# Expert phase: how the gather of the next item's token rows is ordered against the tensor engine's transposes of the current rows

A Trainium2 kernel in raw Bass, reviewed for correctness before it was run.

## The reference

~~~python
import jax, jax.numpy as jnp
from jax import lax
import numpy as np
D_MODEL = 1024
BATCH = 1
SEQ = 1024
DEPTH = 1
HEAD_DIM = 64
N_Q_HEADS = D_MODEL // HEAD_DIM
N_KV_HEADS = max(1, N_Q_HEADS // 8)
GROUP = N_Q_HEADS // N_KV_HEADS
WINDOW = 128
ATTN_BLOCK = 128
ROPE_THETA = 500000.0
ROPE_DIM = HEAD_DIM // 4
Q_WIDTH = N_Q_HEADS * HEAD_DIM
KV_WIDTH = N_KV_HEADS * HEAD_DIM
NEG_INF = -1e30
POOL_WINDOWS = (2, 4, 8, 16)
N_POOL_GROUPS = len(POOL_WINDOWS)
POOL_WIDTH = D_MODEL // 2
POOL_GROUP_WIDTH = POOL_WIDTH // N_POOL_GROUPS
IN_WIDTH = Q_WIDTH + 2 * KV_WIDTH + POOL_WIDTH + 2 * D_MODEL
N_EXPERTS = 32
TOP_K = 4
D_FF = D_MODEL
SWIGLU_ALPHA = 1.702
SWIGLU_LIMIT = 7.0
MOE_BLOCK = 128
RMS_EPS = 1e-5
kernel_name = "hybrid_gated_swa_pool_moe"
def rmsnorm(x, g):
    xf = x.astype(jnp.float32)
    y = xf * lax.rsqrt(jnp.mean(xf * xf, axis=-1, keepdims=True) + RMS_EPS)
    return (y * g.astype(jnp.float32)).astype(x.dtype)
def partial_rope(t, positions):
    half = ROPE_DIM // 2
    inv_freq = jnp.power(jnp.float32(ROPE_THETA), -jnp.arange(half, dtype=jnp.float32) * (2.0 / ROPE_DIM))
    ang = positions.astype(jnp.float32)[..., None] * inv_freq
    cos = jnp.cos(ang)[:, :, None, :]
    sin = jnp.sin(ang)[:, :, None, :]
    tr = t[..., :ROPE_DIM].astype(jnp.float32)
    t1, t2 = tr[..., :half], tr[..., half:]
    rot = jnp.concatenate([t1 * cos - t2 * sin, t2 * cos + t1 * sin], axis=-1).astype(t.dtype)
    return jnp.concatenate([rot, t[..., ROPE_DIM:]], axis=-1)
def sliding_window_gqa(q, k, v, sinks):
    B, S = q.shape[0], q.shape[1]
    NB = S // ATTN_BLOCK
    qb = q.reshape(B, NB, ATTN_BLOCK, N_KV_HEADS, GROUP, HEAD_DIM)
    def band(t):
        tb = t.reshape(B, NB, ATTN_BLOCK, N_KV_HEADS, HEAD_DIM)
        prev = jnp.concatenate([jnp.zeros_like(tb[:, :1]), tb[:, :-1]], axis=1)
        return jnp.concatenate([prev, tb], axis=2)
    kb, vb = band(k), band(v)
    scores = jnp.einsum('bnqhgd,bnkhd->bnhgqk', qb, kb,
                        preferred_element_type=jnp.float32) * (HEAD_DIM ** -0.5)
    qi = jnp.arange(ATTN_BLOCK)[:, None]
    kj = jnp.arange(2 * ATTN_BLOCK)[None, :]
    dist = qi + ATTN_BLOCK - kj
    blk = jnp.arange(NB)[:, None, None]
    valid = (dist >= 0) & (dist < WINDOW) & (blk * ATTN_BLOCK + kj[None] - ATTN_BLOCK >= 0)
    scores = jnp.where(valid[None, :, None, None], scores, NEG_INF)
    sink = jnp.broadcast_to(sinks.astype(jnp.float32).reshape(1, 1, N_KV_HEADS, GROUP, 1, 1),
                            scores.shape[:-1] + (1,))
    probs = jax.nn.softmax(jnp.concatenate([scores, sink], axis=-1), axis=-1)[..., :-1]
    out = jnp.einsum('bnhgqk,bnkhd->bnqhgd', probs.astype(v.dtype), vb)
    return out.reshape(B, S, Q_WIDTH)
def multiscale_causal_pool(u, pool_w, pool_scale):
    B, S = u.shape[0], u.shape[1]
    uf = u.astype(jnp.float32)
    cs0 = jnp.pad(jnp.cumsum(uf, axis=1), ((0, 0), (1, 0), (0, 0)))
    outs = []
    for g, w in enumerate(POOL_WINDOWS):
        sl = slice(g * POOL_GROUP_WIDTH, (g + 1) * POOL_GROUP_WIDTH)
        c = cs0[:, :, sl]
        lower = jnp.pad(c, ((0, 0), (w - 1, 0), (0, 0)))[:, :S]
        total = c[:, 1:] - lower
        count = jnp.minimum(jnp.arange(1, S + 1), w).astype(jnp.float32)[None, :, None]
        outs.append(total / count - uf[:, :, sl])
    pooled = jnp.stack(outs, axis=2)
    mixed = jnp.einsum('bsgc,gcd->bsgd', pooled, pool_w.astype(jnp.float32))
    return (mixed.reshape(B, S, POOL_WIDTH) * pool_scale.astype(jnp.float32)).astype(u.dtype)
def clamped_swiglu(u):
    glu, lin = u[..., :D_FF], u[..., D_FF:]
    glu = jnp.minimum(glu, SWIGLU_LIMIT)
    lin = jnp.clip(lin, -SWIGLU_LIMIT, SWIGLU_LIMIT)
    return glu * jax.nn.sigmoid(SWIGLU_ALPHA * glu) * (lin + 1.0)
def moe_ffn(h, w_router, b_router, w_up, b_up, w_down, b_down):
    T, D = h.shape
    logits = (h @ w_router + b_router).astype(jnp.float32)
    top_vals, top_idx = lax.top_k(logits, TOP_K)
    gates = jax.nn.softmax(top_vals, axis=-1)
    A = T * TOP_K
    e_flat = top_idx.reshape(A).astype(jnp.int32)
    tok_flat = jnp.arange(A, dtype=jnp.int32) // TOP_K
    g_flat = gates.reshape(A)
    order = jnp.argsort(e_flat)
    e_sorted = e_flat[order]
    counts = jnp.bincount(e_flat, length=N_EXPERTS).astype(jnp.int32)
    padded = (counts + MOE_BLOCK - 1) // MOE_BLOCK * MOE_BLOCK
    start = jnp.cumsum(counts) - counts
    pend = jnp.cumsum(padded)
    pstart = pend - padded
    dest = pstart[e_sorted] + jnp.arange(A, dtype=jnp.int32) - start[e_sorted]
    n_slots = (A + MOE_BLOCK - 1) // MOE_BLOCK * MOE_BLOCK + N_EXPERTS * MOE_BLOCK
    n_blocks = n_slots // MOE_BLOCK
    slot_tok = jnp.full((n_slots,), T, jnp.int32).at[dest].set(tok_flat[order])
    slot_gate = jnp.zeros((n_slots,), jnp.float32).at[dest].set(g_flat[order])
    blk_expert = jnp.minimum(
        jnp.searchsorted(pend, jnp.arange(n_blocks, dtype=jnp.int32) * MOE_BLOCK, side='right'),
        N_EXPERTS - 1).astype(jnp.int32)
    h_pad = jnp.concatenate([h, jnp.zeros((1, D), h.dtype)], axis=0)
    xs = h_pad[slot_tok].reshape(n_blocks, MOE_BLOCK, D)
    def expert_block(args):
        xb, e = args
        u = xb @ w_up[e] + b_up[e]
        return clamped_swiglu(u) @ w_down[e] + b_down[e]
    ys = lax.map(expert_block, (xs, blk_expert)).reshape(n_slots, D)
    out = jnp.zeros((T + 1, D), jnp.float32).at[slot_tok].add(
        ys.astype(jnp.float32) * slot_gate[:, None])[:T]
    return out.astype(h.dtype)
def setup_inputs(seed: int = 0) -> dict:
    key = jax.random.key(seed)
    ks = jax.random.split(key, 20)
    L, D = DEPTH, D_MODEL
    nrm = jax.random.normal
    return {
        "x": nrm(ks[0], (BATCH, SEQ, D), jnp.float32),
        "positions": jnp.broadcast_to(jnp.arange(SEQ, dtype=jnp.int32), (BATCH, SEQ)),
        "norm1_g": 1.0 + 0.05 * nrm(ks[1], (L, D), jnp.float32),
        "w_in": nrm(ks[2], (L, D, IN_WIDTH), jnp.float32) * D ** -0.5,
        "b_in": 0.02 * nrm(ks[3], (L, IN_WIDTH), jnp.float32),
        "attn_sinks": nrm(ks[4], (L, N_Q_HEADS), jnp.float32),
        "w_attn_br": nrm(ks[5], (L, Q_WIDTH, D), jnp.float32) * Q_WIDTH ** -0.5,
        "pool_w": nrm(ks[6], (L, N_POOL_GROUPS, POOL_GROUP_WIDTH, POOL_GROUP_WIDTH), jnp.float32) * POOL_GROUP_WIDTH ** -0.5,
        "pool_scale": 1.0 + 0.1 * nrm(ks[7], (L, POOL_WIDTH), jnp.float32),
        "w_pool_br": nrm(ks[8], (L, POOL_WIDTH, D), jnp.float32) * POOL_WIDTH ** -0.5,
        "w_out": nrm(ks[9], (L, D, D), jnp.float32) * D ** -0.5,
        "norm2_g": 1.0 + 0.05 * nrm(ks[10], (L, D), jnp.float32),
        "w_router": nrm(ks[11], (L, D, N_EXPERTS), jnp.float32) * D ** -0.5,
        "b_router": 0.01 * nrm(ks[12], (L, N_EXPERTS), jnp.float32),
        "w_up": nrm(ks[13], (L, N_EXPERTS, D, 2 * D_FF), jnp.float32) * D ** -0.5,
        "b_up": 0.02 * nrm(ks[14], (L, N_EXPERTS, 2 * D_FF), jnp.float32),
        "w_down": nrm(ks[15], (L, N_EXPERTS, D_FF, D), jnp.float32) * D_FF ** -0.5,
        "b_down": 0.02 * nrm(ks[16], (L, N_EXPERTS, D), jnp.float32),
        "normf_g": 1.0 + 0.05 * nrm(ks[17], (D,), jnp.float32),
    }
def reference(x, positions, norm1_g, w_in, b_in, attn_sinks, w_attn_br, pool_w, pool_scale,
              w_pool_br, w_out, norm2_g, w_router, b_router, w_up, b_up, w_down, b_down, normf_g):
    B, S, D = x.shape
    o_q = Q_WIDTH
    o_k = o_q + KV_WIDTH
    o_v = o_k + KV_WIDTH
    o_p = o_v + POOL_WIDTH
    o_ga = o_p + D_MODEL
    for l in range(DEPTH):
        h = rmsnorm(x, norm1_g[l])
        proj = jnp.einsum('bsd,de->bse', h, w_in[l]) + b_in[l]
        q = proj[..., :o_q].reshape(B, S, N_Q_HEADS, HEAD_DIM)
        k = proj[..., o_q:o_k].reshape(B, S, N_KV_HEADS, HEAD_DIM)
        v = proj[..., o_k:o_v].reshape(B, S, N_KV_HEADS, HEAD_DIM)
        u_pool = proj[..., o_v:o_p]
        g_attn = jax.nn.sigmoid(proj[..., o_p:o_ga].astype(jnp.float32))
        g_pool = jax.nn.sigmoid(proj[..., o_ga:].astype(jnp.float32))
        q = partial_rope(q, positions)
        k = partial_rope(k, positions)
        y_attn = sliding_window_gqa(q, k, v, attn_sinks[l]) @ w_attn_br[l]
        y_pool = multiscale_causal_pool(u_pool, pool_w[l], pool_scale[l]) @ w_pool_br[l]
        merged = (g_attn * y_attn.astype(jnp.float32) + g_pool * y_pool.astype(jnp.float32)).astype(x.dtype)
        x = x + merged @ w_out[l]
        h2 = rmsnorm(x, norm2_g[l]).reshape(B * S, D)
        x = x + moe_ffn(h2, w_router[l], b_router[l], w_up[l], b_up[l], w_down[l], b_down[l]).reshape(B, S, D)
    return rmsnorm(x, normf_g)
_drawn_inputs = setup_inputs
def setup_inputs(seed=0):
    import zlib
    import numpy as np
    out = dict(_drawn_inputs(seed))
    spreads = {}
    factors = {'attn_sinks': 4.491, 'b_up': 5.541, 'b_down': 6.387}
    for name, (base, spread) in spreads.items():
        noise = np.random.default_rng([zlib.crc32(name.encode()), seed]).standard_normal(out[name].shape)
        drawn = base * np.exp(spread * noise) if base else spread * noise
        out[name] = __import__('jax').numpy.asarray(drawn.astype(out[name].dtype))
    for name, factor in factors.items():
        out[name] = (out[name] * factor).astype(out[name].dtype)
    return out
~~~

## The kernel before

This version deadlocked:

~~~text
DeadlockException: Deadlock detected!
simulate(): machine quiescent with 32 timeline(s) still parked — deadlock:
  core 0 I-6879: parked on SemWait { wait: SyncWait { sync_type: semaphore, id: 184, ant_name: Some("xt_ready"), wait_mode: sem_ge_reg, wait_value: None, wait_reg: Some("Activation_tmp_6876") }, receive_overhead_ns: 8 }
  core 0 I-6881: parked on DeviceAcquire { device: Engine { engine: Activation, component: WAIT_STAGE }, role: OTHER, parts: DeviceParts { mask: 65535, mode: 0 } }
  core 0 I-7028: parked on SemWait { wait: SyncWait { sync_type: semaphore, id: 191, ant_name: Some("y_ready"), wait_mode: sem_ge_reg, wait_value: None, wait_reg: Some("DVE_tmp_7025") }, receive_overhead_ns: 7 }
  core 0 I-7029: parked on DeviceAcquire { device: Engine { engine: DVE, component: WAIT_STAGE }, role: OTHER, parts: DeviceParts { mask: 65535, mode: 0 } }
  core 0 I-7031: parked on DeviceAcquire { device: Engine { engine: DVE, component: WAIT_STAGE }, role: OTHER, parts: DeviceParts { mask: 65535, mode: 0 } }
  core 0 I-7255: parked on DeviceAcquire { device: Engine { engine: PE, component: WAIT_STAGE }, role: OTHER, parts: DeviceParts { mask: 65535, mode: 0 } }
  core 0 I-7255: parked on SemWait { wait: SyncWait { sync_type: semaphore, id: 180, ant_name: Some("gathered"), wait_mode: sem_ge_reg, wait_value: None, wait_reg: Some("PE_tmp_7252") }, receive_overhead_ns: 29 }
[cut]
~~~

Parts that the change does not touch are left out, as marked.

~~~python
from contextlib import ExitStack
import numpy as np
import concourse.bass as bass
from concourse import mybir
F32 = mybir.dt.float32
F32R = mybir.dt.float32r
I32 = mybir.dt.int32
U32 = mybir.dt.uint32
ALU = mybir.AluOpType
ACT = mybir.ActivationFunctionType
AX_X = mybir.AxisListType.X
P = 128
D = 1024
SEQ = 1024
KT = D // P
HALF = 512
TT = HALF // P
HEADS, KVH, HD = 16, 2, 64
ROPE_DIM, ROPE_THETA = HD // 4, 500000.0
PW = D // 2
POOL_WINDOWS = (2, 4, 8, 16)
NG = len(POOL_WINDOWS)
HIST = 16
O_K = HEADS * HD
O_V = O_K + KVH * HD
O_U = O_V + KVH * HD
O_GA = O_U + PW
O_GP = O_GA + D
E, TOPK, DFF = 32, 4, 1024
EPS = 1e-5
ALPHA, LIMIT = 1.702, 7.0
NEG = -1e30
ITEM = 152
SUB = ITEM // 2
ROUNDS = -(-SEQ // ITEM)
SLOTS_PER_EXPERT = ROUNDS * ITEM
NCODES = SEQ * TOPK
MAX_ITEMS = E + NCODES // ITEM
ITEM_ROW = 64
FREE_CODE = 1 << 20
RAW = 4
SPLIT = 2
SLOT = 2048
PROJ_SLOTS = 8
GATE0 = PROJ_SLOTS
OUT0 = GATE0 + 2 * KT
MIX_SLOTS = OUT0 + 4
SPLITS = PROJ_SLOTS + KT
TILES = ["k0", "k1", "v"] + [f"q{i}" for i in range(8)] + [f"u{i}" for i in range(4)]
ROPED = [0, 1] + list(range(3, 11))
UNITS = TT * HEADS // 2
B_Q, B_U, B_GA, B_GP, B_PS, NB = 2, 10, 14, 22, 30, 34
UP_SLOTS, DOWN_SLOTS = 8, 4
ITEM_SLOTS = UP_SLOTS + DOWN_SLOTS
# ... lines 55 to 104 left out
N_CONSTS = 22
MIX_VECTOR_STEPS = 170
MIX_POOL_STEPS = 22
def decoder_layer(nc, x, positions, norm1_g, w_in, b_in, attn_sinks, w_attn_br, pool_w, pool_scale,
# ... lines 109 to 114 left out
    x2_dram = nc.dram_tensor("x2_rows", [SEQ, D], F32, kind="Internal").ap()
    h2_dram = nc.dram_tensor("h2_rows", [SEQ, D], F32, kind="Internal").ap()
    y_dram = nc.dram_tensor("y_rows", [NCODES, D], F32, kind="Internal").ap()
    slot_dram = nc.dram_tensor("slot_entries", [E * SLOTS_PER_EXPERT, 2], I32, kind="Internal").ap()
    item_dram = nc.dram_tensor("item_entries", [ITEM_ROW, 2], I32, kind="Internal").ap()
    with ExitStack() as whole:
        def sb(name, shape, dt=F32, scope=whole):
            return scope.enter_context(nc.sbuf_tensor(name, shape, dt))
        ps = whole.enter_context(nc.psum_tensor("banks", [P, 8, 512], F32))
# ... lines 124 to 139 left out
def mixer(nc, scope, keep, x_rows, positions, norm1_g, w_in, b_in, attn_sinks, w_attn, pool_w,
          pool_scale, w_pool, w_o, norm2_g, w_router, b_router, c_ident, c_before, c_swap, c_masks,
          c_freq, c_fix, x2_dram, h2_dram, slot_dram, item_dram):
    def sb(name, shape, dt=F32):
        return scope.enter_context(nc.sbuf_tensor(name, shape, dt))
    def sem(name):
        return scope.enter_context(nc.semaphore(name))
# ... lines 147 to 195 left out
    NX = (ROUNDS - 1) * E
# ... lines 197 to 207 left out
    hi_done, lo_done = sem("hi_done"), sem("lo_done")
    xt_ready, h_hi_done, h_lo_done = sem("xt_ready"), sem("h_hi_done"), sem("h_lo_done")
    proj_ready, proj_evac, v_evac = sem("proj_ready"), sem("proj_evac"), sem("v_evac")
    rope_ready, rope_done = sem("rope_ready"), sem("rope_done")
# ... lines 212 to 222 left out
    NPE = len(TILES) - 1
    evac_no = {ti: sum(t != "v" for t in TILES[:ti + 1]) for ti in range(len(TILES))}
    tile_slot = {0: 0, 1: 0, 2: 1, **{3 + i: 2 + i // 2 for i in range(8)}, **{11 + i: 6 + i // 2 for i in range(4)}}
    slot_last = {s: max(t for t, at in tile_slot.items() if at == s) for s in range(PROJ_SLOTS)}
# ... lines 227 to 253 left out
    for s in range(MIX_SLOTS):
        per_half[s % RAW] += 16 * len(loads[s])
        arrived[s] = per_half[s % RAW]
    split_slots = list(range(PROJ_SLOTS)) + [GATE0 + 2 * m for m in range(KT)]
# ... lines 258 to 285 left out
    def hi_part(act, hf, si):
        s = split_slots[si]
        raw_arrived(act, hf, s)
        if si >= SPLIT:
            if si - SPLIT < PROJ_SLOTS:
                act.wait_ge(proj_ready, hf * len(TILES) + slot_last[si - SPLIT] + 1)
            else:
                act.wait_ge(gate_mm, hf * 2 * KT + 2 * (si - SPLIT - PROJ_SLOTS) + 2)
# ... lines 294 to 302 left out
    def _(act):
# ... lines 304 to 315 left out
        consts.append((bias_rows[B_PS:NB, :], pool_scale[0, :].rearrange("(r c) -> r c", c=P)))
        assert len(consts) == N_CONSTS
        for to, src in consts:
            act.dma_start(to, src).then_inc(const_loaded, 16)
# ... lines 320 to 331 left out
        for hf in range(2):
# ... lines 333 to 338 left out
            for kt in range(KT):
                act.wait_ge(xt_ready, hf * 2 * KT + kt + 1)
                nc.scalar.activation(h_hi[:, kt, :], ps[:, kt % 2, :], ACT.Copy).then_inc(h_hi_done, 1)
            for ti, name in enumerate(TILES):
                act.wait_ge(proj_ready, hf * len(TILES) + ti + 1)
                if name != "v":
                    kind, i = name[0], int(name[1:])
# ... lines 346 to 381 left out
            for kt in range(KT):
                act.wait_ge(xt_ready, hf * 2 * KT + KT + kt + 1)
                nc.scalar.activation(q[:, kt, :], ps[:, kt % 2, :], ACT.Copy).then_inc(h2t_evac, 1)
            for t in range(TT):
# ... lines 386 to 388 left out
    def _(pe):
# ... lines 390 to 393 left out
        def transposes(hf, second):
            for kt in range(KT):
# ... lines 396 to 405 left out
                for t in range(TT):
                    ins = nc.tensor.transpose(ps[:, kt % 2, P * t:P * t + P], rows[:, t, P * kt:P * kt + P], ident[:])
                ins.then_inc(xt_ready, 1)
        def three_pass(to, pairs):
            n = len(pairs)
            for i, (whi, wlo, mhi, mlo) in enumerate(pairs):
                nc.tensor.matmul(to, whi, mhi, start=i == 0, stop=False)
                nc.tensor.matmul(to, whi, mlo, start=False, stop=False)
                ins = nc.tensor.matmul(to, wlo, mhi, start=False, stop=i == n - 1)
            return ins
        for hf in range(2):
            transposes(hf, 0)
            pe.wait_ge(h_lo_done, hf * KT + KT)
            def rope(ri):
# ... lines 420 to 422 left out
                if ri >= 2:
                    pe.wait_ge(rope_done, hf * len(ROPED) + ri - 1)
                nc.tensor.matmul(ps[:, 2 + ri % 2, :], swap[:], src, start=True, stop=True).then_inc(rope_ready, 1)
            roped = 0
            for ti, name in enumerate(TILES):
# ... lines 428 to 446 left out
                ins.then_inc(proj_ready, 1)
                while roped < len(ROPED) and ROPED[roped] < ti:
                    rope(roped)
                    roped += 1
            pe.wait_ge(rope_done, hf * len(ROPED) + len(ROPED))
            pe.wait_ge(v_evac, hf + 1)
            pe.wait_ge(proj_evac, hf * NPE + NPE)
            for n in range(UNITS + 3):
                if n < UNITS:
# ... lines 456 to 458 left out
                    for hh in range(2):
                        at = slice(64 * hh, 64 * hh + 64)
                        ins = nc.tensor.matmul(ps[:, (4, 0)[n % 2] + hh, 0:256], q[at, p, P * b:P * b + P],
                                               k[at, p // 4, P * b:P * b + 2 * P], start=True, stop=True)
                    ins.then_inc(scored, 1)
                if 2 <= n < UNITS + 2:
# ... lines 465 to 488 left out
            for g in range(NG):
                nc.tensor.matmul(ps[:, (0, 1, 4, 5)[g], :], pool_mix[:, g, :], pooled[:, g, :], start=True, stop=True).then_inc(mix_ready, 1)
            pe.wait_ge(mix_evac, hf * NG + NG)
            pe.wait_ge(o_evac, hf * UNITS + UNITS)
# ... lines 493 to 529 left out
            for t in range(TT):
                pe.wait_ge(chosen_done, hf * TT + t + 1)
                nc.tensor.matmul(ps[:, 3, 0:E], before[:], chosen[:], start=True, stop=True)
                nc.tensor.matmul(ps[:, 3, E:2 * E], ones[:], chosen[:], start=True, stop=True).then_inc(rank_ready, 1)
    @block.gpsimd
    def _(pool):
        pool.memset(ones[:], 1.0)
        pool.iota(e_row[:], pattern=[[1, E]], base=0, channel_multiplier=0, allow_small_or_imprecise_dtypes=True)
        pool.iota(base[:], pattern=[[SLOTS_PER_EXPERT, E]], base=0, channel_multiplier=0, allow_small_or_imprecise_dtypes=True)
        pool.iota(part1[:], pattern=[[0, 1]], base=1, channel_multiplier=1, allow_small_or_imprecise_dtypes=True)
        pool.iota(first_i[:, 0:1], pattern=[[0, 1]], base=0, channel_multiplier=1)
        pool.iota(first_i[:, 1:2], pattern=[[0, 1]], base=0, channel_multiplier=SLOTS_PER_EXPERT)
# ... lines 542 to 553 left out
        for hf in range(2):
# ... lines 555 to 557 left out
            pool.wait_ge(proj_evac, hf * NPE + NPE)
            pool.wait_ge(rope_done, hf * len(ROPED) + len(ROPED))
            pool.wait_ge(merged_done, hf * KT)
            for g, w in enumerate(POOL_WINDOWS):
# ... lines 562 to 595 left out
        pool.memset(one_x, 1.0)
        pool.iota(x_expert, pattern=[[0, ROUNDS - 1], [1, E]], base=0, channel_multiplier=0, allow_small_or_imprecise_dtypes=True)
        pool.iota(x_base, pattern=[[ITEM, ROUNDS - 1], [SLOTS_PER_EXPERT, E]], base=ITEM, channel_multiplier=0, allow_small_or_imprecise_dtypes=True).then_inc(ready_const, 1)
        pool.wait_ge(scattered, 2 * 16 * TT * TOPK)
        pool.wait_ge(x2_stored, 2 * 16 * TT)
        pool.wait_ge(h2_stored, 2 * 16 * TT)
    @block.vector
    def _(dve):
# ... lines 604 to 609 left out
        MAGIC = 1.5 * 2.0**23
        PI = float(np.float32(3.1415925))
        for hf in range(2):
# ... lines 613 to 639 left out
            for ti, name in enumerate(TILES):
                if name == "v":
                    dve.wait_ge(proj_ready, hf * len(TILES) + ti + 1)
                    nc.vector.tensor_tensor(v[:, 1:, :], ps[:, ti % 2, :].rearrange("p (t n) -> p t n", n=P),
                                            bv_row[:].unsqueeze(1).to_broadcast([P, TT, P]), ALU.add).then_inc(v_evac, 1)
                elif ti in ROPED:
                    ri = ROPED.index(ti)
                    qt = k[:, ti, P:] if ti < 2 else q[:, ti - 3, :]
                    dve.wait_ge(rope_ready, hf * len(ROPED) + ri + 1)
                    nc.vector.tensor_tensor(gate[:, 0, :], ps[:, 2 + ri % 2, :], sin[:], ALU.mult)
                    st.link(nc.vector.tensor_tensor(qt, qt, cos[:], ALU.mult))
                    nc.vector.tensor_tensor(qt, qt, gate[:, 0, :], ALU.add).then_inc(rope_done, 1)
                    dve.wait_ge(rope_done, hf * len(ROPED) + ri + 1)
                s = tile_slot[ti]
                if ti == slot_last[s]:
# ... lines 655 to 684 left out
            nc.vector.tensor_copy(k[:, :, 0:P], k[:, :, HALF:])
            nc.vector.tensor_copy(masks[:, 0, :], masks[:, 1, :])
            nc.vector.tensor_copy(v[:, 0, :], v[:, TT, :])
            for g in range(NG):
                dve.wait_ge(mix_ready, hf * NG + g + 1)
                nc.vector.tensor_scalar(pooled[:, g, :], ps[:, (0, 1, 4, 5)[g], :], bias[:, B_PS + g:B_PS + g + 1], None, ALU.mult).then_inc(mix_evac, 1)
            for m in range(KT):
                bank, g2 = 4 * (m % 2), 2 * (m % 2)
                dve.wait_ge(gate_done, hf * 2 * KT + 2 * m + 2)
                dve.wait_ge(br_ready, hf * KT + m + 1)
                nc.vector.tensor_tensor(gate[:, g2, :], ps[:, bank + 2, :], gate[:, g2, :], ALU.mult)
                st.link(nc.vector.tensor_tensor(gate[:, g2 + 1, :], ps[:, bank + 3, :], gate[:, g2 + 1, :], ALU.mult))
                nc.vector.tensor_tensor(merged[:, m, :], gate[:, g2, :], gate[:, g2 + 1, :], ALU.add).then_inc(merged_done, 1)
                if PROJ_SLOTS + m + 2 < SPLITS:
                    lo_part(dve, hf, PROJ_SLOTS + m + 2)
            for n in range(2):
                for t in range(TT):
                    dve.wait_ge(out_ready, hf * 2 * TT + n * TT + t + 1)
                    part = xs[:, t, 512 * n:512 * n + 512]
                    nc.vector.tensor_tensor(part, ps[:, n * TT + t, :], part, ALU.add).then_inc(x2_done, 1)
            dve.wait_ge(x2_done, hf * 2 * TT + 2 * TT)
            normalise(1, g2_row, h2_rows_done)
            dve.wait_ge(logits_ready, hf + 1)
            st.link(nc.vector.tensor_tensor(logits[:], ps[:, 2, 0:TT * E].rearrange("p (t e) -> p t e", e=E),
                                            br_row[:].unsqueeze(1).to_broadcast([P, TT, E]), ALU.add))
            dve.wait_ge(scattered, hf * 16 * TT * TOPK)
            for t in range(TT):
                tile_at = bass.ds(hf * TT + t, 1)
                g_t = gates[:, tile_at, :].rearrange("p a k -> p (a k)")
                of_t = gate_of[:, tile_at, :].rearrange("p a e -> p (a e)")
                st.link(nc.vector.max(top[:], logits[:, t, :]))
                nc.vector.tensor_scalar(neg_top[:], top[:, 0:1], -1.0, None, ALU.mult).then_inc(top_done, 1)
                st.link(nc.vector.max_index(top_i[:], top[:], logits[:, t, :]))
                st.link(nc.vector.tensor_copy(top_f[:], top_i[:]))
                for c in range(TOPK):
                    ins = nc.vector.tensor_scalar(onehot[:, c, :], e_row[:], top_f[:, c:c + 1], None, ALU.is_equal)
                st.link(ins)
                nc.vector.reduce_sum(chosen[:], onehot[:].rearrange("p k e -> p e k"), AX_X).then_inc(chosen_done, 1)
                dve.wait_ge(etop_done, hf * TT + t + 1)
                st.link(nc.vector.reciprocal(resum[:], esum[:]))
                st.link(nc.vector.tensor_scalar(g_t, etop[:], resum[:, 0:1], None, ALU.mult))
                st.link(nc.vector.tensor_tensor(picked[:], onehot[:], g_t.unsqueeze(2).to_broadcast([P, TOPK, E]), ALU.mult))
                st.link(nc.vector.reduce_sum(of_t, picked[:].rearrange("p k e -> p e k"), AX_X))
                dve.wait_ge(rank_ready, hf * TT + t + 1)
                st.link(nc.vector.tensor_tensor(slot_of[:], ps[:, 3, 0:E], base[:], ALU.add))
                nc.vector.tensor_tensor(base[:], ps[:, 3, E:2 * E], base[:], ALU.add)
                st.link(nc.vector.tensor_tensor(picked[:], onehot[:], slot_of[:].unsqueeze(1).to_broadcast([P, TOPK, E]), ALU.mult))
                st.link(nc.vector.reduce_sum(dest_f[:], picked[:], AX_X))
                nc.vector.tensor_copy(dest[:, t, :], dest_f[:]).then_inc(dest_done, 1)
                dve.wait_ge(dest_done, hf * TT + t + 1)
            assert st.n == MIX_VECTOR_STEPS, st.n
        st = Steps(dve, vstep, 2 * MIX_VECTOR_STEPS)
        dve.wait_ge(ready_const, 2)
        st.link(nc.vector.scalar_tensor_tensor(count[:], e_row[:], float(-SLOTS_PER_EXPERT), base[:], ALU.mult, ALU.add))
        for r in range(1, ROUNDS):
            ins = nc.vector.tensor_scalar(over[:, E * (r - 1):E * r], count[:], float(ITEM * r), None, ALU.is_gt)
        st.link(ins)
        st.link(nc.vector.tensor_tensor_scan(order, one_x, over, 0.0, ALU.mult, ALU.add))
        st.link(nc.vector.tensor_scalar(items_f[:], order[:, NX - 1:NX], float(E), None, ALU.add))
        nc.vector.tensor_copy(n_items[:], items_f[:])
        st.link(nc.vector.tensor_scalar(x_pick, order, part1[:, 0:1], None, ALU.is_equal))
        st.link(nc.vector.tensor_tensor(x_pick, x_pick, over, ALU.mult))
        nc.vector.tensor_tensor(x_expert, x_expert, x_pick, ALU.mult)
        st.link(nc.vector.tensor_tensor(x_base, x_base, x_pick, ALU.mult))
        nc.vector.reduce_sum(extra_f[:, 0:1], x_expert, AX_X)
        st.link(nc.vector.reduce_sum(extra_f[:, 1:2], x_base, AX_X))
        nc.vector.tensor_copy(extra_i[:], extra_f[:]).then_inc(items_done, 1)
def experts(nc, scope, keep, w_up, b_up, w_down, h2_dram, y_dram, slot_dram):
    def sb(name, shape, dt=F32):
        return scope.enter_context(nc.sbuf_tensor(name, shape, dt))
    def sem(name):
        return scope.enter_context(nc.semaphore(name))
    ps, ident, item_row, n_items = keep["ps"], keep["ident"], keep["item_row"], keep["n_items"]
    raw = sb("raw_e", [P, ITEM_SLOTS, SLOT])
    fetched = sb("fetched", [SUB, 2, 2], I32)
    in_work = sb("in_work", [SUB, 2, 2], I32)
    tokens = sb("tokens", [SUB, 2, D])
    xt = sb("xt", [P, KT, ITEM])
    act = sb("act", [P, KT, ITEM])
    glu, lin, sig = sb("glu", [P, 2, 2, ITEM]), sb("lin", [P, 2, 2, ITEM]), sb("sig", [P, 2, 2, ITEM])
    yt = sb("yt", [P, KT, ITEM])
    y = sb("y", [SUB, 2, D])
    bup_rows, bup_t = sb("bup_rows", [E, 2 * DFF]), sb("bup_t", [P, 2 * KT, E])
    bup = sb("bup", [P, 2 * KT])
    raw_loaded = [sem(f"raw_loaded_e{r}") for r in range(ITEM_SLOTS)]
    bup_loaded, bup_tr, bup_ready = sem("bup_loaded"), sem("bup_tr"), sem("bup_ready")
    fetch, copied, gathered, y_scattered = sem("fetch"), sem("copied"), sem("gathered"), sem("y_scattered")
    slot_used, rows_used, xt_ready, xt_done = sem("slot_used"), sem("rows_used"), sem("xt_ready"), sem("xt_done")
    up_read, glu_done, sig_done, act_done = sem("up_read"), sem("glu_done"), sem("sig_done"), sem("act_done")
    yt_done, y_ready, y_done = sem("yt_done"), sem("y_ready"), sem("y_done")
    bias_picked, ticked, y_free, vstep = sem("bias_picked"), sem("ticked"), sem("y_free"), sem("vstep_e")
    XT = [(0, 0, 3), (1, 3, 3), (1, 6, 2)]
    QUARTERS = 4
    VSTEPS = QUARTERS
    block = scope.enter_context(nc.Block())
    def n_of(eng):
        return eng.value_load(n_items[0:1, 0:1], min_val=E, max_val=MAX_ITEMS)
    @block.sync
    def _(sp):
        n = n_of(sp)
        sp.dma_start(bup_rows[:], b_up).then_inc(bup_loaded, 16)
        with sp.Fori(0, n) as item:
            e = sp.value_load(item_row[0:1, bass.ds(2 * item, 1)], min_val=0, max_val=E - 1)
            for s in range(ITEM_SLOTS):
                if s < UP_SLOTS:
                    quarter, which = divmod(s, 2)
                    w, c0 = w_up, DFF * which + 256 * quarter
                else:
                    w, c0 = w_down, 256 * (s - UP_SLOTS)
                sp.wait_ge(slot_used, item * ITEM_SLOTS + s + 1)
                sp.dma_start(raw[:, s, :].rearrange("p (k n) -> p k n", n=256),
                             w[bass.ds(e, 1)].rearrange("a (k p) n -> p (a k) n", p=P)[:, :, c0:c0 + 256]).then_inc(raw_loaded[s], 16)
    @block.scalar
    def _(se):
        def xt_part(item, i):
            bank, k0, nk = XT[i]
            se.wait_ge(xt_ready, item * len(XT) + i + 1)
            nc.scalar.activation(xt[:, k0:k0 + nk, :].rearrange("p k n -> p (k n)"), ps[:, bank, 0:nk * ITEM], ACT.Copy).then_inc(xt_done, 1)
        n = n_of(se)
        for i in range(len(XT)):
            xt_part(0, i)
        with se.Fori(0, n) as item:
            for j in range(QUARTERS):
                se.wait_ge(glu_done, item * QUARTERS + j + 1)
                nc.scalar.activation(sig[:, j % 2], glu[:, j % 2], ACT.Sigmoid, scale=ALPHA).then_inc(sig_done, 1)
            xt_part(item + 1, 0)
            xt_part(item + 1, 1)
            for d in range(DOWN_SLOTS):
                se.wait_ge(slot_used, (item + 1) * ITEM_SLOTS + UP_SLOTS + d + 1)
                nc.scalar.activation(yt[:, 2 * d:2 * d + 2, :].rearrange("p k n -> p (k n)"), ps[:, 3 - d % 2, 0:2 * ITEM], ACT.Copy).then_inc(yt_done, 1)
            xt_part(item + 1, 2)
    @block.vector
    def _(dve):
        dve.sem_inc(y_done, 2)
        n = n_of(dve)
        dve.wait_ge(bup_tr, 1)
        nc.vector.tensor_copy(bup_t[:, 0:KT, :], ps[:, 0, 0:KT * E].rearrange("p (m e) -> p m e", e=E))
        nc.vector.tensor_scalar(bup_t[:, KT:, :], ps[:, 0, KT * E:2 * KT * E].rearrange("p (m e) -> p m e", e=E), 1.0, None,
                                ALU.add).then_inc(bup_ready, 1)
        dve.wait_ge(bup_ready, 1)
        with dve.Fori(0, n) as item:
            st = Steps(dve, vstep, item * VSTEPS)
            e = dve.value_load(item_row[0:1, bass.ds(2 * item, 1)], min_val=0, max_val=E - 1)
            nc.vector.tensor_copy(bup[:], bup_t[:, :, bass.ds(e, 1)].rearrange("p m a -> p (m a)")).then_inc(bias_picked, 1)
            dve.wait_ge(bias_picked, item + 1)
            for j in range(QUARTERS):
                bank, b = 2 * (j % 2), j % 2
                for which, to, clamp, done in ((0, glu, LIMIT, glu_done), (1, lin, LIMIT + 1, up_read)):
                    dve.wait_ge(slot_used, (item + 1) * ITEM_SLOTS + 2 * j + which + 1)
                    for c in range(2):
                        col = KT * which + 2 * j + c
                        ins = nc.vector.tensor_scalar(to[:, b, c, :], ps[:, bank + which, ITEM * c:ITEM * c + ITEM],
                                                      bup[:, col:col + 1], clamp, ALU.add, ALU.min)
                    ins.then_inc(done, 1)
                dve.wait_ge(sig_done, item * QUARTERS + j + 1)
                st.link(nc.vector.tensor_tensor(sig[:, b], glu[:, b], sig[:, b], ALU.mult))
                dve.wait_ge(up_read, item * QUARTERS + j + 1)
                nc.vector.scalar_tensor_tensor(act[:, 2 * j:2 * j + 2, :].rearrange("p c n -> p (c n)"), lin[:, b].rearrange("p c n -> p (c n)"),
                                               1.0 - LIMIT, sig[:, b].rearrange("p c n -> p (c n)"), ALU.max, ALU.mult).then_inc(act_done, 1)
            dve.wait_ge(y_free, item + 1)
            for half in range(2):
                dve.wait_ge(y_ready, item * 2 + half + 1)
                for b in range(2):
                    ins = nc.vector.tensor_copy(y[:, b, 512 * half:512 * half + 512], ps[0:SUB, 4 + 2 * b + half, :])
                ins.then_inc(y_done, 1)
    @block.tensor
    def _(pe):
        pe.sem_inc(slot_used, ITEM_SLOTS)
        pe.sem_inc(rows_used, 1)
        pe.wait_ge(bup_loaded, 16)
        for m in range(2 * KT):
            ins = nc.tensor.transpose(ps[:, 0, E * m:E * m + E], bup_rows[:, P * m:P * m + P], ident[0:E, 0:E])
        ins.then_inc(bup_tr, 1)
        pe.wait_ge(bup_ready, 1)
        n = n_of(pe)
        def transposes(item, i):
            bank, k0, nk = XT[i]
            if i == 0:
                pe.wait_ge(gathered, item * 32 + 32)
            if i == 2:
                pe.wait_ge(xt_done, item * len(XT) + 2)
            for kt in range(k0, k0 + nk):
                for b in range(2):
                    c = ITEM * (kt - k0) + SUB * b
                    ins = nc.tensor.transpose(ps[:, bank, c:c + SUB], tokens[:, b, P * kt:P * kt + P], ident[0:SUB, 0:SUB])
            ins.then_inc(xt_ready, 1)
        def y_transposes(item, d):
            pe.wait_ge(yt_done, item * DOWN_SLOTS + d + 1)
            for m in (2 * d, 2 * d + 1):
                for b in range(2):
                    ins = nc.tensor.transpose(ps[0:SUB, 4 + 2 * b + m // 4, P * (m % 4):P * (m % 4) + P],
                                              yt[:, m, SUB * b:SUB * b + SUB], ident[:])
            if d % 2:
                ins.then_inc(y_ready, 1)
        for i in range(len(XT)):
            transposes(0, i)
        with pe.Fori(0, n) as item:
            for s in range(ITEM_SLOTS):
                up = s < UP_SLOTS
                d = s - UP_SLOTS
                pe.wait_ge(raw_loaded[s], item * 16 + 16)
                if s == 0:
                    pe.wait_ge(xt_done, item * len(XT) + len(XT))
                if up:
                    quarter, which = divmod(s, 2)
                    bank = 2 * (quarter % 2) + which
                    if quarter >= 2 and not which:
                        pe.wait_ge(up_read, item * QUARTERS + quarter - 1)
                else:
                    bank = 3 - d % 2
                    if d == 0:
                        pe.wait_ge(up_read, item * QUARTERS + QUARTERS)
                        transposes(item + 1, 0)
                        transposes(item + 1, 1)
                        pe.wait_ge(act_done, item * QUARTERS + QUARTERS - 1)
                    if d >= 2:
                        pe.wait_ge(yt_done, item * DOWN_SLOTS + d - 1)
                w = raw[:, s, :].rearrange("p (k n) -> p k n", n=256)
                x = xt if up else act
                for c in range(2):
                    for kt in range(KT):
                        if s == UP_SLOTS and c == 0 and kt == KT - 2:
                            pe.wait_ge(act_done, item * QUARTERS + QUARTERS)
                        ins = nc.tensor.matmul(ps[:, bank, ITEM * c:ITEM * c + ITEM], w[:, kt, P * c:P * c + P], x[:, kt, :],
                                               start=kt == 0, stop=kt == KT - 1)
                ins.then_inc(slot_used, 1)
                if d == 1:
                    pe.wait_ge(y_done, item * 2 + 2)
                if d >= 1:
                    y_transposes(item, d - 1)
            transposes(item + 1, 2)
            pe.sem_inc(rows_used, 1)
            y_transposes(item, DOWN_SLOTS - 1)
    @block.gpsimd
    def _(pool):
        pool.sem_inc(y_free, 1)
        n = n_of(pool)
        def held(eng):
            eng.sem_inc(ticked, 1)
        def fetch_item(item):
            b0 = pool.value_load(item_row[0:1, bass.ds(2 * item + 1, 1)], min_val=0, max_val=E * SLOTS_PER_EXPERT - ITEM)
            for b in range(2):
                pool.dma_start(fetched[:, b, :], slot_dram[bass.ds(b0 + SUB * b, SUB), :]).then_inc(fetch, 16)
            pool.wait_ge(fetch, item * 32 + 32)
            pool.wait_ge(rows_used, item + 1)
            held(pool)
            for b in range(2):
                pool.indirect_dma_start(tokens[:, b, :], None, h2_dram,
                                        bass.IndirectOffsetOnAxis(ap=fetched[:, b, 1:2].bitcast(U32), axis=0)).then_inc(gathered, 16)
        fetch_item(pool.snap(0))
        with pool.Fori(0, n) as item:
            pool.wait_ge(gathered, item * 32 + 32)
            held(pool)
            nc.gpsimd.tensor_copy(in_work[:], fetched[:]).then_inc(copied, 1)
            pool.wait_ge(copied, item + 1)
            fetch_item(item + 1)
            pool.wait_ge(y_done, item * 2 + 4)
            held(pool)
            for b in range(2):
                pool.indirect_dma_start(y_dram, bass.IndirectOffsetOnAxis(ap=in_work[:, b, 0:1].bitcast(U32), axis=0),
                                        y[:, b, :], None, bounds_check=NCODES - 1, oob_is_err=False).then_inc(y_scattered, 16)
            pool.wait_ge(y_scattered, item * 32 + 32)
            pool.sem_inc(y_free, 1)
def combine(nc, scope, keep, x2_dram, y_dram, b_down, normf_g, out_rows):
    def sb(name, shape, dt=F32):
        return scope.enter_context(nc.sbuf_tensor(name, shape, dt))
    def sem(name):
        return scope.enter_context(nc.semaphore(name))
    ps, ident, gates, gate_of = keep["ps"], keep["ident"], keep["gates"], keep["gate_of"]
    TILES_C = SEQ // P
    ys = sb("ys", [P, 2, TOPK, D])
    acc = sb("acc", [P, 2, D])
    junk = sb("junk", [P, D])
    bd, gf_row = sb("bd", [E, D]), sb("gf_row", [P, D])
    g_t = sb("g_t", [E, TILES_C, P])
    sumsq, ms, rms, rstd = sb("sumsq_c", [P, 2]), sb("ms_c", [P, 2]), sb("rms_c", [P, 2]), sb("rstd_c", [P, 2])
    loaded = [sem("loaded0"), sem("loaded1")]
    c_loaded, stored = sem("c_loaded"), [sem("stored0"), sem("stored1")]
    gt_ready, gt_done, bias_ready, added, squared, ms_done, rms_done, normed = (
        sem("gt_ready"), sem("gt_done"), sem("bias_ready"), sem("added"), sem("squared"), sem("ms_done_c"), sem("rms_done_c"), sem("normed"))
    vstep = sem("vstep_c")
    VSTEPS = TOPK + 2
    y4 = y_dram.rearrange("(k t p) n -> t p k n", p=P, t=TILES_C)
    x8 = x2_dram.rearrange("(t p) n -> t p n", p=P)
    out8 = out_rows.rearrange("(t p) n -> t p n", p=P)
    block = scope.enter_context(nc.Block())
    @block.sync
    def _(sp):
        sp.dma_start(bd[:], b_down).then_inc(c_loaded, 16)
        sp.dma_start(gf_row[:], normf_g.rearrange("(a n) -> a n", a=1).to_broadcast([P, D])).then_inc(c_loaded, 16)
        with sp.Fori(0, TILES_C // 2) as i:
            for b in range(2):
                sp.wait_ge(stored[b], i * 16 + 16)
                for c in range(TOPK):
                    sp.dma_start(ys[:, b, c, :], y4[bass.ds(2 * i + b, 1), :, c, :].rearrange("a p n -> p (a n)")).then_inc(loaded[b], 16)
                sp.dma_start(acc[:, b, :], x8[bass.ds(2 * i + b, 1)].rearrange("a p n -> p (a n)")).then_inc(loaded[b], 16)
    @block.tensor
    def _(pe):
        for t in range(TILES_C):
            ins = nc.tensor.transpose(ps[0:E, t // 4, P * (t % 4):P * (t % 4) + P], gate_of[:, t, :], ident[:])
        ins.then_inc(gt_ready, 1)
        pe.wait_ge(gt_done, 1)
        pe.wait_ge(c_loaded, 32)
        for t in range(TILES_C):
            if t >= 2:
                pe.wait_ge(added, t - 1)
            for c in range(2):
                ins = nc.tensor.matmul(ps[:, 4 + 2 * (t % 2) + c, :], g_t[:, t, :], bd[:, 512 * c:512 * c + 512], start=True, stop=True)
            ins.then_inc(bias_ready, 1)
    @block.vector
    def _(dve):
        dve.wait_ge(gt_ready, 1)
        nc.vector.tensor_copy(g_t[:].rearrange("p t n -> p (t n)"), ps[0:E, 0:2, :].rearrange("p b n -> p (b n)")).then_inc(gt_done, 1)
        dve.wait_ge(c_loaded, 32)
        with dve.Fori(0, TILES_C // 2) as i:
            st = Steps(dve, vstep, i * 2 * VSTEPS)
            for b in range(2):
                g = gates[:, bass.ds(2 * i + b, 1), :].rearrange("p a k -> p (a k)")
                dve.wait_ge(loaded[b], i * 16 * (TOPK + 1) + 16 * (TOPK + 1))
                for c in range(TOPK):
                    st.link(nc.vector.scalar_tensor_tensor(acc[:, b, :], ys[:, b, c, :], g[:, c:c + 1], acc[:, b, :], ALU.mult, ALU.add))
                dve.wait_ge(bias_ready, 2 * i + b + 1)
                nc.vector.tensor_tensor(acc[:, b, :], ps[:, 4 + 2 * b:6 + 2 * b, :].rearrange("p a n -> p (a n)"), acc[:, b, :], ALU.add).then_inc(added, 1)
                dve.wait_ge(squared, 2 * i + b + 1)
                nc.vector.tensor_scalar(ms[:, b:b + 1], sumsq[:, b:b + 1], 1.0 / D, EPS, ALU.mult, ALU.add).then_inc(ms_done, 1)
                dve.wait_ge(rms_done, 2 * i + b + 1)
                st.link(nc.vector.reciprocal(rstd[:, b:b + 1], rms[:, b:b + 1]))
                st.link(nc.vector.scalar_tensor_tensor(acc[:, b, :], acc[:, b, :], rstd[:, b:b + 1], gf_row[:], ALU.mult, ALU.mult))
                dve.sem_inc(normed, 1)
            assert st.n == 2 * VSTEPS, st.n
    @block.scalar
    def _(act):
        for b in range(2):
            act.sem_inc(stored[b], 16)
        with act.Fori(0, TILES_C // 2) as i:
            for b in range(2):
                act.wait_ge(added, 2 * i + b + 1)
# ... lines 1022 to 1028 left out
INPUTS = ["x", "positions", "norm1_g", "w_in", "b_in", "attn_sinks", "w_attn_br", "pool_w", "pool_scale", "w_pool_br",
          "w_out", "norm2_g", "w_router", "b_router", "w_up", "b_up", "w_down", "b_down", "normf_g"]
def kernel(**inputs):
    import concourse.bacc as bacc
    from concourse.bass_utils import run_bass_kernel_spmd
    nc = bacc.Bacc("TRN2", target_bir_lowering=False, num_devices=1)
    arrays = {f"in_{n}": np.ascontiguousarray(inputs[n]) for n in INPUTS}
    arrays.update({f"in_{n}": a for n, a in shape_constants().items()})
    args = [nc.dram_tensor(n, a.shape, mybir.dt.from_np(a.dtype), kind="ExternalInput").ap() for n, a in arrays.items()]
    out = nc.dram_tensor("out_0", [1, SEQ, D], F32, kind="ExternalOutput").ap()
# ... lines 1039 to 1041 left out
~~~

## The change

The expert phase prefetches item `item + 1`'s token rows into `tokens` while item `item` is computed. The change drops the separate `rows_used` credit counter. The gather now waits on `xt_ready`, the count that the transposes already raise when they finish reading `tokens`. The first fetch needs no wait, since nothing has read the buffer yet, and it is issued with a constant item number.

~~~diff
--- before.py
+++ after.py
@@ -768,9 +768,9 @@
     bup = sb("bup", [P, 2 * KT])
     raw_loaded = [sem(f"raw_loaded_e{r}") for r in range(ITEM_SLOTS)]
     bup_loaded, bup_tr, bup_ready = sem("bup_loaded"), sem("bup_tr"), sem("bup_ready")
     fetch, copied, gathered, y_scattered = sem("fetch"), sem("copied"), sem("gathered"), sem("y_scattered")
-    slot_used, rows_used, xt_ready, xt_done = sem("slot_used"), sem("rows_used"), sem("xt_ready"), sem("xt_done")
+    slot_used, xt_ready, xt_done = sem("slot_used"), sem("xt_ready"), sem("xt_done")
     up_read, glu_done, sig_done, act_done = sem("up_read"), sem("glu_done"), sem("sig_done"), sem("act_done")
     yt_done, y_ready, y_done = sem("yt_done"), sem("y_ready"), sem("y_done")
     bias_picked, ticked, y_free, vstep = sem("bias_picked"), sem("ticked"), sem("y_free"), sem("vstep_e")
     XT = [(0, 0, 3), (1, 3, 3), (1, 6, 2)]
@@ -849,9 +849,8 @@
                 ins.then_inc(y_done, 1)
     @block.tensor
     def _(pe):
         pe.sem_inc(slot_used, ITEM_SLOTS)
-        pe.sem_inc(rows_used, 1)
         pe.wait_ge(bup_loaded, 16)
         for m in range(2 * KT):
             ins = nc.tensor.transpose(ps[:, 0, E * m:E * m + E], bup_rows[:, P * m:P * m + P], ident[0:E, 0:E])
         ins.then_inc(bup_tr, 1)
@@ -912,27 +911,27 @@
                     pe.wait_ge(y_done, item * 2 + 2)
                 if d >= 1:
                     y_transposes(item, d - 1)
             transposes(item + 1, 2)
-            pe.sem_inc(rows_used, 1)
             y_transposes(item, DOWN_SLOTS - 1)
     @block.gpsimd
     def _(pool):
         pool.sem_inc(y_free, 1)
         n = n_of(pool)
         def held(eng):
             eng.sem_inc(ticked, 1)
-        def fetch_item(item):
+        def fetch_item(item, first=False):
             b0 = pool.value_load(item_row[0:1, bass.ds(2 * item + 1, 1)], min_val=0, max_val=E * SLOTS_PER_EXPERT - ITEM)
             for b in range(2):
                 pool.dma_start(fetched[:, b, :], slot_dram[bass.ds(b0 + SUB * b, SUB), :]).then_inc(fetch, 16)
             pool.wait_ge(fetch, item * 32 + 32)
-            pool.wait_ge(rows_used, item + 1)
+            if not first:
+                pool.wait_ge(xt_ready, item * len(XT))
             held(pool)
             for b in range(2):
                 pool.indirect_dma_start(tokens[:, b, :], None, h2_dram,
                                         bass.IndirectOffsetOnAxis(ap=fetched[:, b, 1:2].bitcast(U32), axis=0)).then_inc(gathered, 16)
-        fetch_item(pool.snap(0))
+        fetch_item(0, first=True)
         with pool.Fori(0, n) as item:
             pool.wait_ge(gathered, item * 32 + 32)
             held(pool)
             nc.gpsimd.tensor_copy(in_work[:], fetched[:]).then_inc(copied, 1)
~~~

## The check

The check is the build for the chip, then a run in the instruction-level simulator with its race detector on. The run must end, and the outputs must be finite and agree with the reference within bounds. The ways it can end:

A. it passes
B. a data race: two accesses to the same memory (SBUF, PSUM or DRAM) that nothing orders, a PSUM bank conflict among them
C. a semaphore race: a wait that different increments can meet, or an increment or clear that is not ordered with a wait and can change what the wait sees
D. deadlock or hang: instructions wait on each other for ever, whether the build finds the cycle, the simulator stops, or the run times out
E. NaN or inf turns up in an output or on the way
F. wrong values: finite, but they differ from the reference by more than the check allows
G. a read of memory that was never written or still holds another tile's data, or an access out of bounds
H. the build refuses the kernel: no space, an operand or instruction that the hardware rules do not allow, or a check of the builder such as low-precision accumulation
I. the chip stops the program with an error

## The review, before the run

**Old cycle.** `rows_used` started at 1 and reached 2 only after `transposes(1, 2)`. That needs `gathered >= 64`, which needs `fetch_item(1)`, which waited for `rows_used >= 2`. The parked PE, ACT and DVE waits fit this.

**New wait.** `pool.wait_ge(xt_ready, item * len(XT))` is called with `item + 1`.
- Trip 0 needs 3. The pre-loop `transposes(0, 0..2)` give exactly 3, and they need only `gathered >= 32` from the unguarded first fetch and `xt_done >= 2` from ACT's pre-loop parts.
- Trip i needs 3(i+1). PE trip i-1 raises the last of these at `transposes(item + 1, 2)`, before `y_transposes(item, 3)`. Pool has already waited for that item's `y_done`.
- No cycle remains. On the last trip, item n is fetched, transposed and copied by all three engines alike.

**`tokens`.** Gather i+1 overwrites it after all three groups of item i. The increment sits on the last transpose of each group, and the Trainium skill's TensorE page says matmuls complete in program order. The old trailing `pe.sem_inc` was a sequencer instruction, which the skill's PSUM page says does not signal completion. The new wait is sounder.

**`fetched` and `in_work`.**
- `gathered >= 32(i+1)` and `copied >= i+1` precede the reload of `fetched`.
- `y_scattered >= 32(i+1)` precedes the next write of `in_work`.
- Each pair of DMAs sharing `fetch`, `gathered` or `y_scattered` is waited for in full before the next pair starts.

**First fetch.** With `item` = 0, `bass.ds(1, 1)` and `wait_ge(fetch, 32)` become constants. The mixer already uses `bass.ds` with Python integers.

**PSUM banks.**
- Transposes use banks 0 and 1 after `up_read` 4(i+1). Part 2 reuses bank 1 after `xt_done` 3(i+1)+2.
- Slot 0 of the next item waits for all three copies.
- Up quarters 2 and 3 wait for `up_read` +1 and +2.
- Down slots use banks 3, 2, 3, 2. The third and fourth wait for `yt_done` +1 and +2. Quarter 1 of the next item follows the `yt_done` +4 wait in `y_transposes(item, 3)`.
- Banks 4 and 6 fill while 5 and 7 are idle; then 5 and 7 fill, while DVE may copy 4 and 6. The next item waits for `y_done` 2i+2.

**`xt`, `act`, `yt`, `y`.**
- ACT refills `xt` after an `xt_ready` raised behind all up matmuls.
- `act` and `yt` are rewritten only after `slot_used` passes into the next item.
- `y` is protected by `y_free`: 1 at the start, plus 1 after each completed scatter.

**`raw`.** SP waits for `item * 12 + s + 1`. The initial 12 credits cover trip 0. Each slot has its own `raw_loaded` semaphore with one DMA in flight.

**Bounds.** `MAX_ITEMS` is 58, so the extra prefetch reads column 117 of a 128-entry row. Picks beyond the extras sum to zero, giving expert 0 and base 0. The largest base is 31·1064 + 6·152 = 33896, equal to the declared maximum.

**Values.** `act` row `2j + c` matches the `(k p)` layout of `w_down`. The folded +1 gives bounds 8 and -6. `b_down` enters through `gate_of @ bd`.

**Combine.** `loaded[b]` counts 80 per trip, for 4 + 1 DMAs. `added >= t - 1` guards the bias banks. There are 12 links per trip, equal to `2 * VSTEPS`.

**Least trusted.** The code the deadlock kept from running: the down half, the scatter with `FREE_CODE` rows skipped by `bounds_check`, the loop wrap and `combine`. Part of `combine`'s ACT block and the initialisation of the slot table are not shown.

Chances: A 82, B 5, C 2, D 3, E 1, F 4, G 2, H 1, I 0.

Forecast: A

## The result

The version passed the check.

## Why

The earlier deadlock decides most of this. In that version PE reached `transposes(item + 1, 0)`, with `pe.wait_ge(gathered, item * 32 + 32)`, before `pe.sem_inc(rows_used, 1)` later in the same trip. Pool reached `pool.wait_ge(rows_used, item + 1)` in `fetch_item(item + 1)` before issuing the gather that raises `gathered`.

In trip 0 Pool needed `rows_used` at 2. The counter held 1, and its next increment lay behind a PE wait for `gathered` at 64, so each waited for the other. The pre-loop transposes of item 0 had freed `tokens` without giving a credit, so the count was one short. The tool shows PE parked on `gathered`; the shown lines do not include Pool's wait, and no values are printed.

The new version counts the reads themselves:

- **Threshold.** `pool.wait_ge(xt_ready, item * len(XT))`, called with `item + 1`, needs 3(i+1) in trip i. The pre-loop loop gives 3 and each PE trip 3 more, so trip 0 is met before PE's loop begins. Past the `bup_loaded` and `bup_ready` waits ahead of them, those three groups wait only for the unguarded first gather and `xt_done` at 2, which ACT raises before its own loop.
- **Where the wait binds.** Only in trip 0 is it the sole guard of `tokens`. From trip 1 on, Pool has already passed `pool.wait_ge(y_done, item * 2 + 4)` of the previous trip. That count needs `y_transposes(item, DOWN_SLOTS - 1)`, which follows `transposes(item + 1, 2)` in PE order.
- **Completion.** The increment is `ins.then_inc(xt_ready, 1)` on the last transpose of each group, so it reports that the reads are done.
- **`fetched`.** Its reload in trip i follows `pool.wait_ge(gathered, item * 32 + 32)` and `pool.wait_ge(copied, item + 1)`, so neither the previous gather nor the copy still reads it.
- **`y`.** DVE waits `dve.wait_ge(y_free, item + 1)`, and after its initial credit Pool adds one per trip, only after `y_scattered` reaches 32(i+1).
- **Extra prefetch.** The largest n is 58, so `item + 1` = 58 reads column 117 of a row of 128. PE, ACT and Pool all handle item n, so their counts agree at the loop's end.

Small slips, not run:

- A threshold of `item * len(XT) + len(XT)` would make trip 0 wait for the transposes of item 1, which need the gather behind that wait. The deadlock would return.
- A threshold one lower would be met after two groups in trip 0, while the third group (`kt` 6 and 7) still reads `tokens`. The gather could then overwrite those columns, which is a race.
- Passing `first=True` inside the loop would drop the wait and leave trip 0 unguarded.
- Raising the count by a trailing `pe.sem_inc` would report issue rather than completion.

The evidence does not settle how many items the run used, so the upper end n = 58 may not have been exercised. It also does not show whether `first=True` was needed or a wait for 0 would have served. The code past the old deadlock had no earlier run shown; the pass covers it only for the inputs used.

## On a chip

No chip run is shown. The orders argued above rest on the code's semaphores and on the tensor engine completing its matmuls in program order, and a pass covers them for one set of inputs and the item count these gave. The Trainium skill's "ScalarE: Activation LUTs" page says the chip evaluates functions such as sigmoid from tables fitted to an error budget; nothing shown says that the simulator reproduces those errors, so the numerical margin on a chip is open.

## The review in hindsight

The forecast was right. The deciding step was putting the old cycle and the new threshold side by side: `rows_used >= 2` was unreachable before the gather, while "the pre-loop `transposes(0, 0..2)` give exactly 3", with the waits inside those three groups checked (the `bup_loaded` and `bup_ready` waits ahead of them were not named).

Two places are weaker. The review noted that Pool has already waited for the previous item's `y_done`, but did not draw the consequence: from trip 1 on that wait alone orders the gather behind the transposes, so trip 0 is where the new line carries the weight. That would have told the reader where a threshold set too low does harm.

It also wrote "The next item waits for `y_done` 2i+2". That is the threshold of trip i itself; the next item waits for 2i+4, from `pe.wait_ge(y_done, item * 2 + 2)` with `item` = i+1. The conclusion about the banks is unaffected.

## What to carry to other kernels

When a prefetch waits for a buffer to be released, count the releases of the prologue as well as those of the loop, and write out the first trip's threshold beside what can already have been raised. A credit that an engine gives at the end of a trip cannot serve a prefetch that the same engine waits for earlier in that trip. Where the reading instructions complete in program order, as the tensor engine's matmuls do, counting the reads by an increment on the last reading instruction avoids a separate credit counter that can be one short, and it signals completion rather than issue. Check that order before relying on the last instruction to cover the earlier ones.
